# A change to a kernel

A Trainium2 kernel in raw Bass. Each change is traced through the code before it is run; then its result is given, and at the end why.

## The inputs

From the reference program:

~~~python
D_MODEL = 1024
BATCH = 1
SEQ = 1024
DEPTH = 1
D_MIX = D_MODEL
HEAD_DIM = 64
W_CONV = D_MIX // 4
W_SGU = D_MIX // 4
W_LRU = D_MIX // 2
H_CONV = W_CONV // HEAD_DIM
H_SGU = W_SGU // HEAD_DIM
H_LRU = W_LRU // HEAD_DIM
D_IN = 3 * W_CONV + 2 * W_SGU + 2 * W_LRU
CONV_A_WIDTH = 3
CONV_C_WIDTH = 4
CHUNK = 128
RGLRU_C = 8.0
N_EXPERTS = 32
TOP_K = 4
D_FF_EXPERT = D_MODEL
SWIGLU_LIMIT = 7.0
SWIGLU_ALPHA = 1.702
MOE_BLOCK = 128
N_MOD = 6
EPS = 1e-6
kernel_name = 'hybrid_conv_sgu_rglru_moe_adaln'
_drawn_inputs = setup_inputs
def setup_inputs(seed: int = 0) -> dict:
    key = jax.random.key(seed)
    ks = jax.random.split(key, 32)
    def nrm(k, shape, scale):
        return scale * jax.random.normal(k, shape, jnp.float32)
    u = jax.random.uniform(ks[16], (DEPTH, W_LRU), jnp.float32, minval=0.9, maxval=0.999)
    a0 = u ** (1.0 / RGLRU_C)
    rglru_lambda = jnp.log(a0) - jnp.log1p(-a0)
    return {
        'x': nrm(ks[0], (BATCH, SEQ, D_MODEL), 1.0),
        'c': nrm(ks[1], (BATCH, D_MODEL), 1.0),
        'norm1_g': 1.0 + nrm(ks[2], (DEPTH, D_MODEL), 0.02),
        'norm2_g': 1.0 + nrm(ks[3], (DEPTH, D_MODEL), 0.02),
        'w_ada': nrm(ks[4], (DEPTH, D_MODEL, N_MOD * D_MODEL), 0.2 * D_MODEL ** -0.5),
        'b_ada': nrm(ks[5], (DEPTH, N_MOD * D_MODEL), 0.02),
        'w_in': nrm(ks[6], (DEPTH, D_MODEL, D_IN), D_MODEL ** -0.5),
        'conv_a_w': nrm(ks[7], (DEPTH, CONV_A_WIDTH, W_CONV), CONV_A_WIDTH ** -0.5),
        'sgu_w': nrm(ks[8], (DEPTH, H_SGU, CHUNK, CHUNK), CHUNK ** -0.5),
        'sgu_b': 1.0 + nrm(ks[9], (DEPTH, H_SGU, CHUNK), 0.1),
        'sgu_ln_g': 1.0 + nrm(ks[10], (DEPTH, W_SGU), 0.02),
        'sgu_ln_b': nrm(ks[11], (DEPTH, W_SGU), 0.02),
        'conv_c_w': nrm(ks[12], (DEPTH, CONV_C_WIDTH, W_LRU), CONV_C_WIDTH ** -0.5),
        'conv_c_b': nrm(ks[13], (DEPTH, W_LRU), 0.02),
        'rglru_gate_w': nrm(ks[14], (DEPTH, 2, H_LRU, HEAD_DIM, HEAD_DIM), HEAD_DIM ** -0.5),
        'rglru_gate_b': nrm(ks[15], (DEPTH, 2, H_LRU, HEAD_DIM), 0.02),
        'rglru_lambda': rglru_lambda,
        'mix_norm_g': 1.0 + nrm(ks[17], (DEPTH, D_MIX), 0.02),
        'w_out': nrm(ks[18], (DEPTH, D_MIX, D_MODEL), D_MIX ** -0.5),
        'router_w': nrm(ks[19], (DEPTH, D_MODEL, N_EXPERTS), D_MODEL ** -0.5),
        'router_b': nrm(ks[20], (DEPTH, N_EXPERTS), 0.01),
        'expert_w1': nrm(ks[21], (DEPTH, N_EXPERTS, D_MODEL, 2 * D_FF_EXPERT), D_MODEL ** -0.5),
        'expert_b1': nrm(ks[22], (DEPTH, N_EXPERTS, 2 * D_FF_EXPERT), 0.01),
        'expert_w2': nrm(ks[23], (DEPTH, N_EXPERTS, D_FF_EXPERT, D_MODEL), D_FF_EXPERT ** -0.5),
        'expert_b2': nrm(ks[24], (DEPTH, N_EXPERTS, D_MODEL), 0.01),
        'final_norm_g': 1.0 + nrm(ks[25], (D_MODEL,), 0.02),
    }
def setup_inputs(seed=0):
    import zlib
    import numpy as np
    out = dict(_drawn_inputs(seed))
    spreads = {}
    factors = {'norm1_g': 7.444,
     'norm2_g': 5.266,
     'sgu_b': 5.975,
     'sgu_ln_g': 30.708,
     'sgu_ln_b': 33.997,
     'conv_c_b': 3.699,
     'rglru_gate_b': 8.0,
     'mix_norm_g': 8.0,
     'router_b': 7.367,
     'expert_b1': 25.751,
     'expert_b2': 64.0,
     'final_norm_g': 7.87}
    for name, (base, spread) in spreads.items():
        noise = np.random.default_rng([zlib.crc32(name.encode()), seed]).standard_normal(out[name].shape)
        drawn = base * np.exp(spread * noise) if base else spread * noise
        out[name] = __import__('jax').numpy.asarray(drawn.astype(out[name].dtype))
    for name, factor in factors.items():
        out[name] = (out[name] * factor).astype(out[name].dtype)
    return out
~~~

## The kernel

This version passes the check below. Parts that the changes do not touch are left out, as marked.

~~~python
import concourse.bass as bass
from concourse import mybir
from contextlib import ExitStack
P = 128
BANK = 512
def decoder_kernel(nc, x, c, norm1_g, norm2_g, w_ada, b_ada, w_in, conv_a_w, sgu_w, sgu_b, sgu_ln_g,
                   sgu_ln_b, conv_c_w, conv_c_b, gate_w, gate_b, lam, mix_g, w_out, router_w,
                   router_b, w1, b1, w2, b2, final_g, out):
    f32, f32r, bf16 = mybir.dt.float32, mybir.dt.float32r, mybir.dt.bfloat16
    i32, u32 = mybir.dt.int32, mybir.dt.uint32
    ALU, ACT, AX = mybir.AluOpType, mybir.ActivationFunctionType, mybir.AxisListType
    ds = bass.ds
    SEQ, D = x.shape[1], x.shape[2]
    TT, KT = SEQ // P, D // P
    E = router_w.shape[2]
    TOPK = 4
    FF = w2.shape[2]
    WC = conv_a_w.shape[2]
    WL = conv_c_w.shape[2]
    LJ, CJ = WL // P, WC // P
    NMOD = 6
    EPS = 1e-6
    LIMIT, ALPHA = 7.0, 1.702
    GELU_C, GELU_A = 0.7978845608028654, 0.044715
    PASS = 2 * P
    NPASS = E + SEQ * TOPK // PASS
    NBLK = 2 * (NPASS + 1)
    KU = KT // 2
    UNIT = KU * BANK
    PADROW = SEQ
    mod_d = nc.dram_tensor("mod_d", (NMOD * D,), f32, kind="Internal").ap()
# ... lines 32 to 37 left out
    pass_d = nc.dram_tensor("pass_d", (P, 2), i32, kind="Internal").ap()
    xf = x[0]
    outf = out[0]
    ctx = ExitStack()
    with ctx:
        def sb(name, shape, dt, where=ctx):
            return where.enter_context(nc.sbuf_tensor(name, shape, dt))
        def sem(name):
            return ctx.enter_context(nc.semaphore(name))
        rawA = sb("rawA", [P, 3, UNIT], f32)
        whi = sb("whi", [P, 3, KU, BANK], f32r)
        wlo = sb("wlo", [P, 3, KU, BANK], f32r)
# ... lines 50 to 56 stand in the diff
        wcur = sb("wcur", [P, 2], f32)
        xpad = sb("xpad", [P, 2], f32)
        mhalf = sb("mhalf", [P, TT], f32)
        front = ExitStack()
        hTh = sb("hTh", [P, KT, SEQ], f32r, front)
        hTl = sb("hTl", [P, KT, SEQ], f32r, front)
        yT = sb("yT", [P, KT, SEQ], f32, front)
        T = sb("T", [P, 5, SEQ], f32, front)
        ones = sb("ones", [P, P], f32, front)
        ccol = sb("ccol", [P, KT], f32, front)
# ... lines 67 to 69 left out
        lamc = sb("lamc", [P, LJ], f32, front)
        sp = sb("sp", [P, 6, LJ], f32, front)
        cw = sb("cw", [P, 4, LJ], f32, front)
        cb = sb("cb", [P, LJ], f32, front)
        caw = sb("caw", [P, 3, CJ], f32, front)
# ... lines 75 to 81 stand in the diff
        mv = sb("mv", [P, TT, 2], f32, front)
        ssq = sb("ssq", [P, KT, TT], f32, front)
        rg = sb("rg", [P, 3, TT], f32, front)
        modrow = sb("modrow", [1, 2, BANK], f32, front)
# ... lines 86 to 132 left out
        Wd = T[:, 2, 0:TT * E].rearrange("p (t e) -> p t e", e=E)
# ... lines 134 to 140 stand in the diff
        whi3 = sb("whi3", [P, KU, BANK], f32r, held)
        wlo3 = sb("wlo3", [P, KU, BANK], f32r, held)
# ... lines 143 to 154 left out
        last = ExitStack()
# ... lines 156 to 163 left out
        bk = [ctx.enter_context(nc.psum_tensor(f"bank{i}", [P, BANK], f32)) for i in range(8)]
# ... lines 165 to 180 stand in the diff
        s_h = sem("s_h")
        s_tp = sem("s_tp")
        s_thi = sem("s_thi")
        s_tlo = sem("s_tlo")
        s_hi = sem("s_hi")
        s_z = sem("s_z")
        s_ze = sem("s_ze")
        s_par = sem("s_par")
        s_lng = sem("s_lng")
        s_sgt = sem("s_sgt")
        s_sgc = sem("s_sgc")
        s_sa = sem("s_sa")
        s_sd = sem("s_sd")
        s_sp = sem("s_sp")
        s_sm = sem("s_sm")
# ... lines 196 to 211 left out
        s_x1 = [sem("s_x10"), sem("s_x11")]
# ... lines 213 to 272 left out
        f_a = sem("f_a")
# ... lines 274 to 280 stand in the diff
        TERMS = 9
# ... lines 282 to 296 stand in the diff
                return [(3 * WC, 2 * WC)]
            base = 3 * WC + 2 * WC
            if m[0] == "L":
                return [(base + WL + 2 * P * m[1], 2 * P), (base + 2 * P * m[1], 2 * P)]
            return [(WC * a + P * m[1], P) for a in range(3)]
        def raw_count(u):
# ... lines 303 to 311 stand in the diff
                groups += [(i, "tok", t) for t in range(TT)]
            elif m[0] == "L":
# ... lines 314 to 318 left out
        HS = SEQ // 2
# ... lines 320 to 344 left out
        def _(eng):
            small = 0
            def load(dst, src):
                nonlocal small
                eng.dma_start(dst, src).then_inc(s_small, 16)
                small += 16
# ... lines 351 to 357 stand in the diff
                    for s0, wd in columns(n):
                        src = w_in[0].rearrange("(k p) n -> p k n", p=P)[:, KU * h:KU * h + KU, s0:s0 + wd]
                        eng.dma_start(dst[:, :, at:at + wd], src).then_inc(s_raw[u % 3], 16)
                        at += wd
                else:
# ... lines 363 to 370 stand in the diff
                    load(gateW[64 * d:64 * d + 64, g, :, 64 * d:64 * d + 64],
# ... lines 372 to 377 left out
            load(cb[:, :], conv_c_b[0].rearrange("(j p) -> p j", p=P))
            for k in range(3):
# ... lines 380 to 411 stand in the diff
                for t in range(TT):
# ... lines 413 to 436 left out
            def w_unit(e, v):
                dst = (rawA if v % 6 < 3 else rawB)[:, v % 3, :].rearrange("p (k n) -> p k n", n=BANK)
                if v < 8:
                    ch, h = v // 2, v % 2
                    col = (ch % 2) * FF + (ch // 2) * BANK
                    w = w1[0, ds(e, 1)]
                else:
                    ch, h = (v - 8) % 2, (v - 8) // 2
                    col = ch * BANK
                    w = w2[0, ds(e, 1)]
                src = w.rearrange("a (k p) n -> p (a k) n", p=P)[:, KU * h:KU * h + KU, col:col + BANK]
                eng.dma_start(dst, src).then_inc(e_raw[v % 6], 16)
            def b1_chunk(e, ch):
# ... lines 450 to 456 stand in the diff
            for ch in range(2):
# ... lines 458 to 466 left out
            eng.dma_start(b2s, b2[0]).then_inc(s_b2, 16)
# ... lines 468 to 474 stand in the diff
                          slot_d.rearrange("(p b) c -> p b c", p=P)).then_inc(s_tab, 16)
# ... lines 476 to 510 left out
        def _(pool):
            pool.memset(ident[:, :], 0.0).then_inc(s_const, 1)
            pool.memset(ones[:, :], 1.0).then_inc(s_const, 1)
            pool.memset(mhalf[:, :], -0.5).then_inc(s_const, 1)
# ... lines 515 to 529 stand in the diff
            pool.wait_ge(s_h0, TT)
            power(rs[:, :], mv[:, :, 1], 1.0, s_sp, 0, TT)
# ... lines 532 to 627 left out
        def _(act):
# ... lines 629 to 631 left out
            def hi_unit(i):
# ... lines 633 to 640 left out
                A(whi[:, i % 3].rearrange("p k n -> p (k n)"), rawA[:, u % 3, :], ACT.Copy).then_inc(s_hi, 1)
# ... lines 642 to 651 stand in the diff
                for what in POINTS[point]:
                    if what != "a":
# ... lines 654 to 695 stand in the diff
            Y = T[:, 0:2, :].rearrange("p a (t n) -> p (a t) n", n=WC)
            act.wait_ge(s_sd, 4 * N_S + 3 * TT + 2 + 4)
# ... lines 698 to 705 left out
            for j in range(LJ):
# ... lines 707 to 716 left out
                act.wait_ge(s_ze, q0 + 2)
                act.wait_ge(s_small, SMALL)
# ... lines 719 to 726 stand in the diff
                for h in range(2):
                    A(T[:, 0, half(h)], bk[4 + h][:, :], ACT.Tanh, scale=0.5, bias=gateBh[:, 0, j:j + 1]).then_inc(s_la, 1)
                act.wait_ge(s_la, N_LA * j + 3)
                A(T[:, 0, :], T[:, 0, :], ACT.Tanh, scale=sp[:, 5, j:j + 1], bias=sp[:, 5, j:j + 1]).then_inc(s_la, 1)
# ... lines 731 to 888 left out
            for t in range(TT):
# ... lines 890 to 892 left out
                A(fsq[:, :], fx[:, t % 3, :], ACT.Square, accum_out=fss[:, t:t + 1]).then_inc(f_a, 1)
        @block.vector
        def _(dve):
# ... lines 896 to 962 stand in the diff
                ins.then_inc(s_par, 1)
                par += 1
                dve.wait_ge(s_par, par)
# ... lines 966 to 974 left out
            plink(V.tensor_scalar(sp[:, 5, :], lamc[:, :], -1.0, 0.0, ALU.mult, ALU.max))
            plink(V.scalar_tensor_tensor(sp[:, 5, :], sp[:, 4, :], 2.0, sp[:, 5, :], ALU.mult, ALU.add))
# ... lines 977 to 1049 stand in the diff
                def link(ins):
                    nonlocal ld
                    ins.then_inc(s_ld, 1)
# ... lines 1053 to 1055 left out
                dve.wait_ge(s_la, la + 1)
# ... lines 1057 to 1064 stand in the diff
                link(V.tensor_scalar(T[:, 1, :], T[:, 0, :], 1.0, None, ALU.add))
# ... lines 1066 to 1109 left out
            for i in range(2 * TT):
# ... lines 1111 to 1125 left out
                if i >= 2:
                    dve.wait_ge(s_x1[i % 2], 16 * (i // 2))
# ... lines 1128 to 1134 stand in the diff
            def logits(t):
# ... lines 1136 to 1319 left out
        def _(pe):
# ... lines 1321 to 1337 stand in the diff
                for i, ((ah, al), (bh, bl)) in enumerate(pairs):
                    mm(dst, ah, bh, start=i == 0, stop=False)
# ... lines 1340 to 1368 stand in the diff
                    pairs = [((hTh[:, k, tok_at(b)], hTl[:, k, tok_at(b)]), (wh(k), wl(k))) for k in range(KT)]
                else:
                    c0 = slice(P * a, P * a + P)
# ... lines 1372 to 1381 stand in the diff
            pe.wait_ge(s_sd, 4 * N_S + 3 * TT + 2)
            pe.wait_ge(s_sgc, 2)
            V_ = yT[:, 2 * CJ + 2:2 * CJ + 4, :].rearrange("p a (t n) -> p (a t) n", n=WC)
            for h in range(4):
                mm(bk[4 + h][:, :], sgW[:, h, :], V_[:, :, 64 * h:64 * h + 64], start=True, stop=True).then_inc(s_sm, 1)
            Y = T[:, 0:2, :].rearrange("p a (t n) -> p (a t) n", n=WC)
# ... lines 1388 to 1405 left out
            def squares(tile):
                for t in range(TT):
                    last = mm(bk[4][:, t:t + 1], T[:, tile, tok_at(t)], ones[:, 0:1], start=True, stop=True)
                last.then_inc(s_ls, 1)
            q = TT + 3
            for j in range(LJ):
                q0 = first_group[1] + 4 * j
                while q < q0 + 4:
# ... lines 1414 to 1421 stand in the diff
                pe.wait_ge(s_la, N_LA * j + 10)
# ... lines 1423 to 1428 stand in the diff
                pe.wait_ge(s_ca, N_CA * j + 2)
# ... lines 1430 to 1436 stand in the diff
                        pe.wait_ge(s_yl, KT)
                        pe.wait_ge(s_ze, len(groups))
                        pe.wait_ge(s_adac, len(ADA))
# ... lines 1440 to 1575 left out
def kernel(**inputs):
# ... lines 1577 to 1582 left out
    for name in _INS:
        a = _np.ascontiguousarray(inputs[name])
        arrays[f"in_{name}_dram"] = a
        args.append(nc.dram_tensor(f"in_{name}_dram", a.shape, _mybir.dt.from_np(a.dtype), kind="ExternalInput").ap())
    for i, (shape, dtype) in enumerate(_OUTS):
        dt = _mybir.dt.from_np(_np.dtype(dtype))
        args.append(nc.dram_tensor(f"out_{i}_dram", shape, dt, kind="ExternalOutput").ap())
# ... lines 1590 to 1593 left out
~~~

## The check

Each version is built for the chip and then run in the instruction-level simulator with its race detector on. The run must end, and the outputs must be finite and agree with the reference within bounds. A version can fail by a data race, a semaphore race, a deadlock, NaN or inf, wrong values, a read of memory that it has not written, or a refusal by the build. The simulator fills memory that was never written with NaN and refuses most reads of bytes that still belong to an earlier tile. The race detector takes semaphore waits and drains, with what follows from them, as order. Queue order serves between TensorE's matmuls and transposes, except in the row-tile case below; on another engine it does not order a compute instruction's write after an earlier compute instruction's read, whatever the distance. It also counts as data races, when nothing orders them, two engines on one PSUM bank and 32-partition quadrant, reads included; two matmuls from different row tiles of one tiling mode into one bank and quadrant; and two Pool instructions in which different Q7 cores both read or both write the same 16 partitions, the cores being counted from each operand's start partition. A wait on an engine's compute instruction covers its earlier compute instructions. Most reads of SBUF or PSUM bytes last written under another tensor's name are refused, padding included.

## Change 1, to the kernel above

~~~diff
--- before.py
+++ after.py
@@ -50,7 +50,7 @@
         ident = sb("ident", [P, P], f32)
         idx_tab = sb("idx_tab", [P, NBLK], u32)
         wgt_tab = sb("wgt_tab", [P, NBLK], f32)
-        pass_tab = sb("pass_tab", [1, 2 * P], i32)
+        pass_tab = sb("pass_tab", [1, NBLK], i32)
         tiny = sb("tiny", [P, 3], f32)
         idx_g = sb("idx_g", [P, 2], u32)
         idx_s = sb("idx_s", [P, 2], u32)
@@ -75,7 +75,8 @@
         mixg = sb("mixg", [P, KT], f32, front)
         sgW = sb("sgW", [P, 4, P], f32, front)
         sgB = sb("sgB", [P, 4], f32, front)
-        acc = sb("acc", [P, BANK], f32, front)
+        acc = sb("acc", [P, 2, BANK], f32, front)
+        brows = sb("brows", [NMOD * D // BANK, BANK], f32, front)
         ss = sb("ss", [P, TT], f32, front)
         rs = sb("rs", [P, TT], f32, front)
         bnst = sb("bnst", [P, TT, 6], f32, front)
@@ -134,7 +135,10 @@
         init_tab = T[:, 2, 512:512 + 2 * NBLK].bitcast(i32).rearrange("p (b c) -> p b c", c=2)
         b2s = T[0:E, 0, :]
         stage = T[:, 4, :].rearrange("p (a n) -> p a n", a=2)
-        lng = T[:, 4, 0:2 * WC].rearrange("p (a n) -> p a n", a=2)
+        lng = yT[:, 2, 0:2 * WC].rearrange("p (a n) -> p a n", a=2)
+        x_slot = lambda t: T[:, 0, :] if t == 4 else yT[:, (4 + t if t < 4 else t - 1), :]
+        Z_AT = (T[:, 1, :], T[:, 0, :], T[:, 2, :], T[:, 1, :])
+        W_AT = (yT[:, 3, :], T[:, 4, :], T[:, 3, :], yT[:, 3, :])
         front.close()
         held = ExitStack()
         rawB = sb("rawB", [P, 3, UNIT], f32, held)
@@ -165,16 +169,17 @@
         s_const = sem("s_const")
         s_small = sem("s_small")
         s_raw = [sem(f"s_raw{i}") for i in range(3)]
+        s_ccol = sem("s_ccol")
+        s_brows = sem("s_brows")
         s_used = sem("s_used")
+        s_usede = sem("s_usede")
         s_adap = sem("s_adap")
         s_adam = sem("s_adam")
         s_adac = sem("s_adac")
-        s_adab = sem("s_adab")
         s_adad = [sem("s_adad0"), sem("s_adad1")]
-        s_brow = [sem("s_brow0"), sem("s_brow1")]
         s_bc = sem("s_bc")
         s_A = sem("s_A")
-        s_x = [sem("s_x0"), sem("s_x1")]
+        s_x = [sem(f"s_x{i}") for i in range(5)]
         s_sq = sem("s_sq")
         s_rp = sem("s_rp")
         s_h0 = sem("s_h0")
@@ -274,7 +279,7 @@
         f_p = sem("f_p")
         f_o = [sem(f"f_o{i}") for i in range(3)]
         e_end = sem("e_end")
-        SMALL = 16 * 19
+        SMALL = 16 * 18
         N_S, N_LD, N_LA, N_CD, N_CA = 5, 14, 11, 4, 3
         R_MASK, R_WD, R_RANK, R_SLOT, R_PASS = 7, 12, 24, 33, 44
         POOL_UNITS = (5, 10)
@@ -282,15 +287,21 @@
         PAR_DONE = 2 + 5 + (TERMS - 1) + 5
         ZEROED = 3
         MIX = ["S"] + [("L", j) for j in range(LJ // 2)] + [("C", j) for j in range(CJ)]
-        order = [("ada", n, h) for n in range(4) for h in range(2)]
-        rest = [("ada", n, h) for n in range(4, NMOD * D // BANK) for h in range(2)]
-        for i, m in enumerate(MIX):
-            order += [("mix", i, h) for h in range(2)]
-            order += rest[4 * i:4 * i + 4] if i + 1 < len(MIX) else rest[4 * i:]
+        ada = lambda a, b: [("ada", n, h) for n in range(a, b) for h in range(2)]
+        mix = lambda i: [("mix", i, h) for h in range(2)]
+        order = ada(0, 3) + mix(0) + ada(3, 4) + mix(1) + ada(4, 6) + mix(2) + ada(6, 9) + mix(3) + ada(9, 12) + mix(4)
+        assert len(MIX) == 5 and NMOD * D // BANK == 12
         order += [("out", n, h) for n in range(2) for h in range(2)]
         split = [u for u in order if u[0] != "ada"]
         NF = len(order)
         ADA = [n for k, n, h in order if k == "ada" and h == 0]
+        NOW = 4
+        on_pe = lambda i: i % 2 == 1 or i >= NOW
+        freed = []
+        for k, n, h in order:
+            on = s_usede if k == "ada" and on_pe(n) else s_used
+            freed.append((on, 1 + sum(f[0] is on for f in freed)))
+        USED = sum(f[0] is s_used for f in freed)
         def columns(i):
             m = MIX[i]
             if m == "S":
@@ -303,9 +314,9 @@
             return 16 * sum(dmas(order[v]) for v in range(u % 3, u + 1, 3))
         def dmas(unit):
             return len(columns(unit[1])) if unit[0] == "mix" else 1
-        POINTS = {"start": ["a"] * 4 + [0, 1], "h": ["a"] * 2 + [2], "gating": [3],
-                  "mixing": ["a"] * 2 + [4], "lru1": [5] + ["a"] * 2 + [6], "lru3": [7] + ["a"] * 2 + [8],
-                  "conv0": [9, 10], "conv1": [11, 12], "out0": [13]}
+        POINTS = {"start": ["a"] * 3 + [0, 1] + ["a"], "h": [2], "gating": [3], "mixing": ["a"] * 2,
+                  "lru0": [4], "lru1": [5, "a"], "lru2": ["a"] * 2, "lru3": [6, 7, "a"],
+                  "conv0": ["a"] * 2 + [8, 9, 10], "conv1": [11, 12], "out0": [13]}
         groups = []
         for i, m in enumerate(MIX):
             if m == "S":
@@ -351,7 +362,7 @@
             def unit(u):
                 kind, n, h = order[u]
                 if u >= 3:
-                    eng.wait_ge(s_used, u - 2)
+                    eng.wait_ge(*freed[u - 3])
                 dst = rawA[:, u % 3, :].rearrange("p (k n) -> p k n", n=BANK)
                 if kind == "mix":
                     at = 0
@@ -363,8 +374,22 @@
                     w = (w_ada if kind == "ada" else w_out)[0].rearrange("(k p) n -> p k n", p=P)
                     eng.dma_start(dst, w[:, KU * h:KU * h + KU, BANK * n:BANK * n + BANK])\
                        .then_inc(s_raw[u % 3], 16)
-            load(ccol[:, :], c[0].rearrange("(k p) -> p k", p=P))
+            def x_tile(t):
+                if t >= 5:
+                    eng.wait_ge(s_h0, t - 4)
+                    eng.wait_ge(s_sq, t - 4)
+                eng.dma_start(x_slot(t), xf[P * t:P * t + P, :]).then_inc(s_x[t % 5], 16)
+            eng.dma_start(ccol[:, :], c[0].rearrange("(k p) -> p k", p=P)).then_inc(s_ccol, 16)
             for u in range(3):
+                unit(u)
+            eng.dma_start(brows[:, :], b_ada[0].rearrange("(i n) -> i n", n=BANK)).then_inc(s_brows, 16)
+            x_tile(0)
+            x_tile(1)
+            for u in range(3, 6):
+                unit(u)
+                x_tile(u - 1)
+            eng.dma_start(yT[:, 2, :], norm1_g[0:1, :].to_broadcast([P, D])).then_inc(s_bc, 16)
+            for u in range(6, 10):
                 unit(u)
             for d in range(2):
                 for g in range(2):
@@ -380,32 +405,19 @@
                 load(caw[:, k, :], conv_a_w[0, k].rearrange("(j p) -> p j", p=P))
             load(mixg[:, :], mix_g[0].rearrange("(j p) -> p j", p=P))
             load(sgB[:, :], sgu_b[0].rearrange("h t -> t h"))
-            load(yT[:, 3, 0:4 * P].rearrange("p (h s) -> p h s", s=P), sgu_w[0].rearrange("h t s -> t h s"))
+            load(sgW[:, :, :], sgu_w[0].rearrange("h t s -> t h s"))
             assert small == SMALL
-            for u in range(3, 8):
+            for t in range(5, TT):
+                x_tile(t)
+            eng.wait_ge(s_A, 1)
+            eng.dma_start(lng[:, 0, :], sgu_ln_g[0:1, :].to_broadcast([P, WC])).then_inc(s_lng, 16)
+            eng.dma_start(lng[:, 1, :], sgu_ln_b[0:1, :].to_broadcast([P, WC])).then_inc(s_lng, 16)
+            for u in range(10, NF):
                 unit(u)
-            eng.wait_ge(s_adad[0], 32)
-            eng.wait_ge(s_adad[1], 32)
-            eng.dma_start(yT[:, 0, :], mod_d[0:D].rearrange("(a n) -> a n", a=1).to_broadcast([P, D]))\
-               .then_inc(s_bc, 16)
-            eng.dma_start(yT[:, 1, :], mod_d[D:2 * D].rearrange("(a n) -> a n", a=1).to_broadcast([P, D]))\
-               .then_inc(s_bc, 16)
-            eng.dma_start(yT[:, 2, :], norm1_g[0:1, :].to_broadcast([P, D])).then_inc(s_bc, 16)
-            for u in range(8, NF):
-                unit(u)
-                if u == 10:
-                    for t in range(TT):
-                        if t >= 2:
-                            eng.wait_ge(s_h0, t - 1)
-                            eng.wait_ge(s_sq, t - 1)
-                        eng.dma_start(T[:, t % 2, :], xf[P * t:P * t + P, :]).then_inc(s_x[t % 2], 16)
-                    eng.wait_ge(s_sq, TT)
-                    eng.dma_start(lng[:, 0, :], sgu_ln_g[0:1, :].to_broadcast([P, WC])).then_inc(s_lng, 16)
-                    eng.dma_start(lng[:, 1, :], sgu_ln_b[0:1, :].to_broadcast([P, WC])).then_inc(s_lng, 16)
             eng.wait_ge(s_yl, KT)
             eng.wait_ge(s_ls, LJ + CJ)
-            eng.wait_ge(s_adad[0], 16 * (NMOD * D // BANK // 2))
-            eng.wait_ge(s_adad[1], 16 * (NMOD * D // BANK // 2))
+            for i in range(2):
+                eng.wait_ge(s_adad[i], 16 * ((len(ADA) - NOW) // 2))
             eng.dma_start(T[:, 4, :], mod_d[2 * D:3 * D].rearrange("(a n) -> a n", a=1).to_broadcast([P, D]))\
                .then_inc(s_bc2, 16)
             for n in range(2):
@@ -450,7 +462,7 @@
                 col = (ch % 2) * FF + (ch // 2) * BANK
                 eng.dma_start(b1s[:, ch % 2, :], b1[0, ds(e, 1), col:col + BANK].to_broadcast([P, BANK]))\
                    .then_inc(e_b1[ch % 2], 16)
-            eng.wait_ge(s_used, NF)
+            eng.wait_ge(s_used, USED)
             eng.wait_ge(s_o, 6 * TT)
             for v in range(6):
                 w_unit(0, v)
@@ -468,7 +480,7 @@
             eng.wait_ge(s_r, R_PASS)
             eng.dma_start(pass_d, pcoli).then_inc(s_pt, 16)
             eng.wait_ge(s_pt, 16)
-            eng.dma_start(pass_tab[0:1, :], pass_d.rearrange("p c -> (p c)").rearrange("(a n) -> a n", a=1))\
+            eng.dma_start(pass_tab[0:1, :], pass_d[0:NPASS + 1, :].rearrange("p c -> (p c)").rearrange("(a n) -> a n", a=1))\
                .then_inc(s_ptl, 16)
             eng.wait_ge(s_scat, 16 * TT * TOPK)
             eng.dma_start(T[:, 3, 0:2 * NBLK].bitcast(i32).rearrange("p (b c) -> p b c", c=2),
@@ -515,15 +527,17 @@
             pool.wait_ge(s_const, 3)
             pool.affine_select(out=ident[:, :], in_=ident[:, :], compare_op=ALU.not_equal, fill=1.0,
                                base=0, pattern=[[-1, P]], channel_multiplier=1).then_inc(s_const, 1)
-            pool.wait_ge(s_small, SMALL)
-            sg = yT[:, 3, 0:4 * P].rearrange("p (h s) -> p h s", s=P)
-            pool.affine_select(out=sg, in_=sg, compare_op=ALU.is_ge, fill=0.0, base=0,
-                               pattern=[[0, 4], [-1, P]], channel_multiplier=1).then_inc(s_const, 1)
             def power(dst, src, scale, done, step, n, e=1):
                 pool.tensor_scalar(dst, src, scale, EPS, ALU.mult, ALU.add).then_inc(done, 1)
                 pool.wait_ge(done, step + 1)
                 pool.tensor_tensor(dst, dst, mhalf[:, 0:n], ALU.pow).then_inc(done, 1)
-            for t in range(TT):
+            for t in range(5):
+                pool.wait_ge(s_sq, t + 1)
+                power(rs[:, t:t + 1], ss[:, t:t + 1], 1.0 / D, s_rp, 2 * t, 1)
+            pool.wait_ge(s_small, SMALL)
+            pool.affine_select(out=sgW[:, :, :], in_=sgW[:, :, :], compare_op=ALU.is_ge, fill=0.0, base=0,
+                               pattern=[[0, 4], [-1, P]], channel_multiplier=1).then_inc(s_const, 1)
+            for t in range(5, TT):
                 pool.wait_ge(s_sq, t + 1)
                 power(rs[:, t:t + 1], ss[:, t:t + 1], 1.0 / D, s_rp, 2 * t, 1)
             pool.wait_ge(s_sd, 4 * N_S + 2 * TT)
@@ -642,10 +656,6 @@
             def copy_group(q, dst):
                 act.wait_ge(s_z, q + 1)
                 A(dst, bk[q % 3][:, :], ACT.Copy).then_inc(s_ze, 1)
-            act.wait_ge(s_par, 2)
-            A(sp[:, 1, :], sp[:, 0, :], ACT.Exp, scale=-1.0).then_inc(s_sgc, 1)
-            act.wait_ge(s_sgt, 1)
-            A(sgW[:, :, :].rearrange("p h t -> p (h t)"), bk[7][:, :], ACT.Copy).then_inc(s_sgc, 1)
             rows = 0
             def stream(point):
                 nonlocal rows
@@ -654,42 +664,65 @@
                         hi_unit(what)
                         continue
                     i, rows = rows, rows + 1
-                    col = slice(BANK * ADA[i], BANK * ADA[i] + BANK)
-                    if i >= 1:
-                        act.wait_ge(s_adad[(i - 1) % 2], 16 * ((i - 1) // 2 + 1))
-                    act.dma_start(modrow[0:1, 1, :], b_ada[0:1, col]).then_inc(s_brow[i % 2], 16)
                     act.wait_ge(s_adam, i + 1)
-                    A(modrow[0:1, 0, :], bk[3][0:1, :], ACT.Copy).then_inc(s_adac, 1)
-                    act.wait_ge(s_adab, i + 1)
-                    act.dma_start(mod_d[col].rearrange("(a n) -> a n", a=1), modrow[0:1, 0, :])\
-                       .then_inc(s_adad[i % 2], 16)
+                    if i < NOW:
+                        A(yT[:, i // 2, half(i % 2)], bk[i][:, :], ACT.Copy).then_inc(s_adac, 1)
+                        continue
+                    n = i - NOW
+                    if n >= 2:
+                        act.wait_ge(s_adad[n % 2], 16 * (n // 2))
+                    A(modrow[0:1, n % 2, :], bk[3][0:1, :], ACT.Copy).then_inc(s_adac, 1)
+                    act.wait_ge(s_adac, i + 1)
+                    act.dma_start(mod_d[BANK * ADA[i]:BANK * ADA[i] + BANK].rearrange("(a n) -> a n", a=1),
+                                  modrow[0:1, n % 2, :]).then_inc(s_adad[n % 2], 16)
+            def square(t):
+                act.wait_ge(s_x[t % 5], 16 * (t // 5 + 1))
+                if t:
+                    act.wait_ge(s_sq, t)
+                A(T[:, 4, :], x_slot(t), ACT.Square, accum_out=ss[:, t:t + 1]).then_inc(s_sq, 1)
+            square(0)
+            square(1)
             stream("start")
-            for t in range(TT + 1):
-                if t < TT:
-                    act.wait_ge(s_x[t % 2], 16 * (t // 2 + 1))
-                    if t:
-                        act.wait_ge(s_sq, t)
-                    A(T[:, 4, :], T[:, t % 2, :], ACT.Square, accum_out=ss[:, t:t + 1]).then_inc(s_sq, 1)
-                if t >= 1:
+            for t in range(2, 5):
+                square(t)
+            def z_token(t):
+                if t == 2:
+                    act.wait_ge(s_h0, 5)
+                    act.wait_ge(s_sq, 5)
+                if t == 4:
+                    act.wait_ge(s_tp, 2 * TT)
+                if t == 6:
+                    act.wait_ge(s_sd, N_S)
+                copy_group(t, Z_AT[t // 2][:, BANK * (t % 2):BANK * (t % 2) + BANK])
+            for t in range(TT + 2):
+                if 1 <= t <= TT:
                     for h in range(2):
                         q = 2 * (t - 1) + h
                         act.wait_ge(s_tp, q + 1)
                         A(hTh[:, 4 * h:4 * h + 4, tok_at(t - 1)],
                           bk[4 + q % 4][:, :].rearrange("p (k s) -> p k s", s=P), ACT.Copy).then_inc(s_thi, 1)
+                if 5 <= t + 3 < TT:
+                    square(t + 3)
+                if 3 <= t < TT + 1:
+                    z_token(t - 3)
             stream("h")
+            act.wait_ge(s_par, 2)
+            A(sp[:, 1, :], sp[:, 0, :], ACT.Exp, scale=-1.0).then_inc(s_sgc, 1)
             for b in range(TT // 2):
-                z, w = 2 * (b % 2), 2 * (b % 2) + 1
+                if b == 1:
+                    act.wait_ge(s_sq, TT)
+                if b == 2:
+                    act.wait_ge(s_tp, 2 * TT)
+                if b == 3:
+                    for t in (6, 7):
+                        z_token(t)
+                act.wait_ge(s_ze, 2 * b + 2)
+                A(W_AT[b], Z_AT[b], ACT.Square).then_inc(s_sa, 1)
                 if b == 0:
-                    act.wait_ge(s_h0, TT)
-                    act.wait_ge(s_tp, 2 * TT)
-                if b >= 2:
-                    act.wait_ge(s_sd, N_S * (b - 1))
-                for t in (2 * b, 2 * b + 1):
-                    copy_group(t, T[:, z, BANK * (t % 2):BANK * (t % 2) + BANK])
-                act.wait_ge(s_ze, 2 * b + 2)
-                A(T[:, w, :], T[:, z, :], ACT.Square).then_inc(s_sa, 1)
+                    act.wait_ge(s_sgt, 1)
+                    A(sgW[:, :, :].rearrange("p h t -> p (h t)"), bk[7][:, :], ACT.Copy).then_inc(s_sgc, 1)
                 act.wait_ge(s_sd, N_S * b + 2)
-                A(T[:, w, :], T[:, w, :], ACT.Tanh, scale=GELU_C).then_inc(s_sa, 1)
+                A(W_AT[b], W_AT[b], ACT.Tanh, scale=GELU_C).then_inc(s_sa, 1)
                 if b == 2:
                     stream("gating")
             stream("mixing")
@@ -719,8 +752,7 @@
                 if j:
                     act.wait_ge(s_lg, 2 * j)
                 A(T[:, 1, :], T[:, 0, :], ACT.Identity, scale=cw[:, 3, j:j + 1], bias=cb[:, j:j + 1]).then_inc(s_la, 1)
-                if j % 2:
-                    stream(f"lru{j}")
+                stream(f"lru{j}")
                 act.wait_ge(s_ld, N_LD * j + 3)
                 act.wait_ge(s_par, PAR_DONE)
                 act.wait_ge(s_lg, 2 * j + 1)
@@ -896,67 +928,119 @@
             V = nc.vector
             half = lambda h: slice(HS * h, HS * h + HS)
             tok_at = lambda t: slice(P * t, P * t + P)
-            used = 0
             lows = 0
+            sums = 0
             adap = 0
-            def lo_unit():
-                nonlocal used, lows
-                assert order[used][0] != "ada", order[used]
-                dve.wait_ge(s_hi, lows + 1)
-                V.tensor_tensor(wlo[:, lows % 3].rearrange("p k n -> p (k n)"), rawA[:, used % 3, :],
-                                whi[:, lows % 3].rearrange("p k n -> p (k n)").bitcast(f32),
-                                ALU.subtract).then_inc(s_used, 1)
-                used += 1
-                lows += 1
             def ada_sum(i):
-                nonlocal used, adap
-                if i == 0:
-                    dve.wait_ge(s_small, SMALL)
-                else:
-                    dve.wait_ge(s_adam, i)
+                nonlocal adap
+                dst = acc[:, i // 2, :]
                 for h in range(2):
-                    assert order[used] == ("ada", ADA[i], h), (order[used], i, h)
-                    dve.wait_ge(s_raw[used % 3], raw_count(used))
+                    u = order.index(("ada", ADA[i], h))
+                    dve.wait_ge(s_raw[u % 3], raw_count(u))
                     for k in range(KU):
-                        w = rawA[:, used % 3, BANK * k:BANK * k + BANK]
+                        w = rawA[:, u % 3, BANK * k:BANK * k + BANK]
                         ck = ccol[:, KU * h + k:KU * h + k + 1]
                         if h == 0 and k == 0:
-                            ins = V.tensor_scalar(acc[:, :], w, ck, None, ALU.mult)
+                            ins = V.tensor_scalar(dst, w, ck, None, ALU.mult)
                         else:
                             if k:
                                 dve.wait_ge(s_adap, adap)
                             else:
-                                dve.wait_ge(s_used, used)
-                            ins = V.scalar_tensor_tensor(acc[:, :], w, ck, acc[:, :], ALU.mult, ALU.add)
+                                dve.wait_ge(s_used, freed[u - 1][1])
+                            ins = V.scalar_tensor_tensor(dst, w, ck, dst, ALU.mult, ALU.add)
                         if k < KU - 1:
                             ins.then_inc(s_adap, 1)
                             adap += 1
                     ins.then_inc(s_used, 1)
-                    used += 1
-            def ada_bias(i):
-                dve.wait_ge(s_adac, i + 1)
-                dve.wait_ge(s_brow[i % 2], 16 * (i // 2 + 1))
-                V.tensor_tensor(modrow[0:1, 0, :], modrow[0:1, 0, :], modrow[0:1, 1, :], ALU.add).then_inc(s_adab, 1)
-            sums = 0
             def stream(point):
-                nonlocal sums
-                due = None
-                for what in POINTS[point] + [None]:
+                nonlocal lows, sums
+                for what in POINTS[point]:
                     if what == "a":
-                        ada_sum(sums)
-                    if due is not None:
-                        ada_bias(due)
-                        due = None
-                    if what == "a":
-                        due, sums = sums, sums + 1
-                    elif what is not None:
-                        assert what == lows
-                        lo_unit()
+                        if not on_pe(sums):
+                            ada_sum(sums)
+                        sums += 1
+                        continue
+                    assert what == lows
+                    dve.wait_ge(s_hi, lows + 1)
+                    V.tensor_tensor(wlo[:, lows % 3].rearrange("p k n -> p (k n)"), rawA[:, order.index(split[lows]) % 3, :],
+                                    whi[:, lows % 3].rearrange("p k n -> p (k n)").bitcast(f32),
+                                    ALU.subtract).then_inc(s_used, 1)
+                    lows += 1
             V.memset(gateW[0:64, :, :, 64:P], 0.0)
             V.memset(gateW[64:P, :, :, 0:64], 0.0).then_inc(s_par, 1)
-            dve.wait_ge(s_small, SMALL)
-            V.scalar_tensor_tensor(sp[:, 0, :], lamc[:, :], -1.0, lamc[:, :], ALU.mult, ALU.max).then_inc(s_par, 1)
+            dve.wait_ge(s_ccol, 16)
             stream("start")
+            dve.wait_ge(s_bc, 16)
+            dve.wait_ge(s_adac, NOW)
+            V.scalar_tensor_tensor(yT[:, 1, :], yT[:, 1, :], 1.0, yT[:, 2, :], ALU.add, ALU.mult).then_inc(s_A, 1)
+            dve.wait_ge(s_A, 1)
+            def h_low(t):
+                for h in range(2):
+                    q = 2 * t + h
+                    dve.wait_ge(s_thi, q + 1)
+                    V.tensor_tensor(hTl[:, 4 * h:4 * h + 4, tok_at(t)], bk[4 + q % 4][:, :].rearrange("p (k s) -> p k s", s=P),
+                                    hTh[:, 4 * h:4 * h + 4, tok_at(t)].bitcast(f32), ALU.subtract).then_inc(s_tlo, 1)
+            for t in range(TT):
+                dve.wait_ge(s_rp, 2 * t + 2)
+                dve.wait_ge(s_x[t % 5], 16 * (t // 5 + 1))
+                if t >= 2:
+                    dve.wait_ge(s_tp, 2 * (t - 2) + 2)
+                V.scalar_tensor_tensor(T[:, 2 + t % 2, :], x_slot(t), rs[:, t:t + 1], yT[:, 1, :],
+                                       ALU.mult, ALU.mult).then_inc(s_h0, 1)
+                dve.wait_ge(s_h0, t + 1)
+                V.tensor_tensor(T[:, 2 + t % 2, :], T[:, 2 + t % 2, :], yT[:, 0, :], ALU.add).then_inc(s_h, 1)
+                if t >= 1:
+                    h_low(t - 1)
+                if t == 3:
+                    dve.wait_ge(s_small, SMALL)
+                    V.scalar_tensor_tensor(sp[:, 0, :], lamc[:, :], -1.0, lamc[:, :], ALU.mult, ALU.max).then_inc(s_par, 1)
+            h_low(TT - 1)
+            stream("h")
+            U_ = yT[:, 2 * CJ:2 * CJ + 2, :].rearrange("p a (t n) -> p (a t) n", n=WC)
+            V_ = yT[:, 2 * CJ + 2:2 * CJ + 4, :].rearrange("p a (t n) -> p (a t) n", n=WC)
+            sd = 0
+            def slink(ins):
+                nonlocal sd
+                ins.then_inc(s_sd, 1)
+                sd += 1
+                dve.wait_ge(s_sd, sd)
+            for b in range(TT // 2):
+                z, w = Z_AT[b], W_AT[b]
+                dve.wait_ge(s_sa, 2 * b + 1)
+                slink(V.tensor_scalar(w, w, GELU_A, 1.0, ALU.mult, ALU.add))
+                slink(V.tensor_tensor(w, w, z, ALU.mult))
+                dve.wait_ge(s_sa, 2 * b + 2)
+                slink(V.scalar_tensor_tensor(w, w, 1.0, z, ALU.add, ALU.mult))
+                g = w.rearrange("p (t n) -> p t n", n=2 * WC)
+                slink(V.tensor_scalar(U_[:, 2 * b:2 * b + 2, :], g[:, :, 0:WC], 0.5, None, ALU.mult))
+                slink(V.tensor_scalar(V_[:, 2 * b:2 * b + 2, :], g[:, :, WC:2 * WC], 0.5, None, ALU.mult))
+                if b == 2:
+                    stream("gating")
+            stream("mixing")
+            for t in range(TT):
+                V.bn_stats(bnst[:, t, :], V_[:, t, :]).then_inc(s_sd, 1)
+            sd += TT
+            for t in range(TT):
+                dve.wait_ge(s_sd, sd)
+                V.bn_aggr(mv[:, t, :], bnst[:, t, :]).then_inc(s_sd, 1)
+            sd += TT
+            dve.wait_ge(s_sp, 2)
+            for t in range(TT):
+                V.tensor_scalar(V_[:, t, :], V_[:, t, :], mv[:, t, 0:1], rs[:, t:t + 1], ALU.subtract,
+                                ALU.mult).then_inc(s_sd, 1)
+            sd += TT
+            dve.wait_ge(s_sd, sd)
+            dve.wait_ge(s_lng, 32)
+            slink(V.tensor_tensor(V_, V_, lng[:, 0:1, :].to_broadcast([P, TT, WC]), ALU.mult))
+            slink(V.tensor_tensor(V_, V_, lng[:, 1:2, :].to_broadcast([P, TT, WC]), ALU.add))
+            assert sd == 4 * N_S + 3 * TT + 2
+            Y = T[:, 0:2, :].rearrange("p a (t n) -> p (a t) n", n=WC)
+            for h in range(4):
+                dve.wait_ge(s_sm, h + 1)
+                V.scalar_tensor_tensor(Y[:, :, 64 * h:64 * h + 64], bk[4 + h][:, :].rearrange("p (t n) -> p t n", n=64),
+                                       sgB[:, h:h + 1], U_[:, :, 64 * h:64 * h + 64], ALU.add,
+                                       ALU.mult).then_inc(s_sd, 1)
+            sd += 4
             par = 2
             def plink(ins):
                 nonlocal par
@@ -977,73 +1061,6 @@
             plink(V.tensor_scalar(sp[:, 5, :], sp[:, 5, :], 2.0, None, ALU.mult))
             plink(V.tensor_scalar(gateBh[:, :, :], gateB[:, :, :], 0.5, None, ALU.mult))
             assert par == PAR_DONE, par
-            dve.wait_ge(s_bc, 48)
-            V.scalar_tensor_tensor(yT[:, 1, :], yT[:, 1, :], 1.0, yT[:, 2, :], ALU.add, ALU.mult).then_inc(s_A, 1)
-            dve.wait_ge(s_A, 1)
-            def h_low(t):
-                for h in range(2):
-                    q = 2 * t + h
-                    dve.wait_ge(s_thi, q + 1)
-                    V.tensor_tensor(hTl[:, 4 * h:4 * h + 4, tok_at(t)], bk[4 + q % 4][:, :].rearrange("p (k s) -> p k s", s=P),
-                                    hTh[:, 4 * h:4 * h + 4, tok_at(t)].bitcast(f32), ALU.subtract).then_inc(s_tlo, 1)
-            for t in range(TT):
-                dve.wait_ge(s_rp, 2 * t + 2)
-                dve.wait_ge(s_x[t % 2], 16 * (t // 2 + 1))
-                if t >= 2:
-                    dve.wait_ge(s_tp, 2 * (t - 2) + 2)
-                V.scalar_tensor_tensor(T[:, 2 + t % 2, :], T[:, t % 2, :], rs[:, t:t + 1], yT[:, 1, :],
-                                       ALU.mult, ALU.mult).then_inc(s_h0, 1)
-                dve.wait_ge(s_h0, t + 1)
-                V.tensor_tensor(T[:, 2 + t % 2, :], T[:, 2 + t % 2, :], yT[:, 0, :], ALU.add).then_inc(s_h, 1)
-                if t >= 1:
-                    h_low(t - 1)
-            h_low(TT - 1)
-            stream("h")
-            U_ = yT[:, 2 * CJ:2 * CJ + 2, :].rearrange("p a (t n) -> p (a t) n", n=WC)
-            V_ = yT[:, 2 * CJ + 2:2 * CJ + 4, :].rearrange("p a (t n) -> p (a t) n", n=WC)
-            sd = 0
-            def slink(ins):
-                nonlocal sd
-                ins.then_inc(s_sd, 1)
-                sd += 1
-                dve.wait_ge(s_sd, sd)
-            for b in range(TT // 2):
-                z, w = 2 * (b % 2), 2 * (b % 2) + 1
-                dve.wait_ge(s_sa, 2 * b + 1)
-                slink(V.tensor_scalar(T[:, w, :], T[:, w, :], GELU_A, 1.0, ALU.mult, ALU.add))
-                slink(V.tensor_tensor(T[:, w, :], T[:, w, :], T[:, z, :], ALU.mult))
-                dve.wait_ge(s_sa, 2 * b + 2)
-                slink(V.scalar_tensor_tensor(T[:, w, :], T[:, w, :], 1.0, T[:, z, :], ALU.add, ALU.mult))
-                g = T[:, w, :].rearrange("p (t n) -> p t n", n=2 * WC)
-                slink(V.tensor_scalar(U_[:, 2 * b:2 * b + 2, :], g[:, :, 0:WC], 0.5, None, ALU.mult))
-                slink(V.tensor_scalar(V_[:, 2 * b:2 * b + 2, :], g[:, :, WC:2 * WC], 0.5, None, ALU.mult))
-                if b == 2:
-                    stream("gating")
-            stream("mixing")
-            for t in range(TT):
-                V.bn_stats(bnst[:, t, :], V_[:, t, :]).then_inc(s_sd, 1)
-            sd += TT
-            for t in range(TT):
-                dve.wait_ge(s_sd, sd)
-                V.bn_aggr(mv[:, t, :], bnst[:, t, :]).then_inc(s_sd, 1)
-            sd += TT
-            dve.wait_ge(s_sp, 2)
-            for t in range(TT):
-                V.tensor_scalar(V_[:, t, :], V_[:, t, :], mv[:, t, 0:1], rs[:, t:t + 1], ALU.subtract,
-                                ALU.mult).then_inc(s_sd, 1)
-            sd += TT
-            dve.wait_ge(s_sd, sd)
-            dve.wait_ge(s_lng, 32)
-            slink(V.tensor_tensor(V_, V_, lng[:, 0:1, :].to_broadcast([P, TT, WC]), ALU.mult))
-            slink(V.tensor_tensor(V_, V_, lng[:, 1:2, :].to_broadcast([P, TT, WC]), ALU.add))
-            assert sd == 4 * N_S + 3 * TT + 2
-            Y = T[:, 0:2, :].rearrange("p a (t n) -> p (a t) n", n=WC)
-            for h in range(4):
-                dve.wait_ge(s_sm, h + 1)
-                V.scalar_tensor_tensor(Y[:, :, 64 * h:64 * h + 64], bk[4 + h][:, :].rearrange("p (t n) -> p t n", n=64),
-                                       sgB[:, h:h + 1], U_[:, :, 64 * h:64 * h + 64], ALU.add,
-                                       ALU.mult).then_inc(s_sd, 1)
-            sd += 4
             N = SEQ
             for j in range(LJ):
                 ld = N_LD * j
@@ -1057,8 +1074,7 @@
                 for k in (1, 2, 3):
                     link(V.scalar_tensor_tensor(T[:, 1, k:N], T[:, 0, 0:N - k], cw[:, 3 - k, j:j + 1], T[:, 1, k:N],
                                                 ALU.mult, ALU.add))
-                if j % 2:
-                    stream(f"lru{j}")
+                stream(f"lru{j}")
                 dve.wait_ge(s_la, la + 6)
                 link(V.scalar_tensor_tensor(T[:, 2, :], T[:, 2, :], 1.0, T[:, 1, :], ALU.add, ALU.mult))
                 dve.wait_ge(s_lg, 2 * j + 2)
@@ -1128,7 +1144,7 @@
                 olink(V.tensor_tensor(T[:, i % 2, BANK:2 * BANK], tt, T[:, 2 + i % 2, 0:BANK], ALU.add))
                 if i == TT - 1:
                     stream("out0")
-            assert used == NF
+            assert lows == len(split)
             dve.wait_ge(s_bc2, 16 * 6)
             V.scalar_tensor_tensor(yT[:, 1, :], yT[:, 1, :], 1.0, yT[:, 2, :], ALU.add, ALU.mult).then_inc(s_A2, 1)
             dve.wait_ge(s_A2, 1)
@@ -1321,17 +1337,34 @@
             mm = nc.tensor.matmul
             tok_at = lambda t: slice(P * t, P * t + P)
             half = lambda h: slice(HS * h, HS * h + HS)
-            sums = 0
             ada_unit = [u for u, o in enumerate(order) if o[0] == "ada" and o[2] == 1]
             split_unit = [u for u, o in enumerate(order) if o[0] != "ada"]
+            sums = NOW
+            def channel_sum(i):
+                m = P if i < NOW else 1
+                for h in range(2):
+                    u = ada_unit[i] + h - 1
+                    pe.wait_ge(s_raw[u % 3], raw_count(u))
+                    for k in range(KU):
+                        ck = ccol[:, KU * h + k:KU * h + k + 1]
+                        last = mm(bk[min(i, 3)][0:m, :], ck.to_broadcast([P, m]), rawA[:, u % 3, BANK * k:BANK * k + BANK],
+                                  start=h == 0 and k == 0, stop=False)
+                    last.then_inc(s_usede, 1)
+            def finish_sum(i):
+                m = P if i < NOW else 1
+                dst, n = bk[min(i, 3)][0:m, :], ADA[i]
+                if not on_pe(i):
+                    pe.wait_ge(*freed[ada_unit[i]])
+                    mm(dst, ones[:, 0:m], acc[:, i // 2, :], start=True, stop=False)
+                mm(dst, ident[0:NMOD * D // BANK, n:n + 1].to_broadcast([NMOD * D // BANK, m]), brows[:, :],
+                   start=False, stop=True).then_inc(s_adam, 1)
             def stream(point):
                 nonlocal sums
                 for what in POINTS[point]:
                     if what == "a":
-                        pe.wait_ge(s_used, ada_unit[sums] + 1)
-                        if sums:
-                            pe.wait_ge(s_adac, sums)
-                        mm(bk[3][:, :], ones[:, :], acc[:, :], start=True, stop=True).then_inc(s_adam, 1)
+                        pe.wait_ge(s_adac, sums)
+                        channel_sum(sums)
+                        finish_sum(sums)
                         sums += 1
             def three(dst, pairs):
                 last = None
@@ -1340,29 +1373,13 @@
                     mm(dst, ah, bl, start=False, stop=False)
                     last = mm(dst, al, bh, start=False, stop=i == len(pairs) - 1)
                 return last
-            pe.wait_ge(s_const, 5)
-            for h in range(4):
-                last = nc.tensor.transpose(bk[7][:, P * h:P * h + P], yT[:, 3, P * h:P * h + P], ident[:, :])
-            last.then_inc(s_sgt, 1)
-            stream("start")
-            pe.wait_ge(s_sgc, 2)
-            for t in range(TT):
-                pe.wait_ge(s_h, t + 1)
-                for hf in range(2):
-                    q = 2 * t + hf
-                    if q >= 4:
-                        pe.wait_ge(s_tlo, q - 3)
-                    for k in range(4):
-                        last = nc.tensor.transpose(bk[4 + q % 4][:, P * k:P * k + P],
-                                                   T[:, 2 + t % 2, P * (4 * hf + k):P * (4 * hf + k) + P], ident[:, :])
-                    last.then_inc(s_tp, 1)
             def group(q):
                 i, a, b = groups[q]
                 u = 2 * i
                 wh = lambda k: whi[:, (u + k // KU) % 3, k % KU]
                 wl = lambda k: wlo[:, (u + k // KU) % 3, k % KU]
                 if q == first_group[i]:
-                    pe.wait_ge(s_used, split_unit[u + 1] + 1)
+                    pe.wait_ge(*freed[split_unit[u + 1]])
                 if q >= 3:
                     pe.wait_ge(s_ze, q - 2)
                 if a == "tok":
@@ -1372,10 +1389,34 @@
                     pairs = [((wh(k)[:, c0], wl(k)[:, c0]), (hTh[:, k, half(b)], hTl[:, k, half(b)]))
                              for k in range(KT)]
                 three(bk[q % 3][:, :], pairs).then_inc(s_z, 1)
+            pe.wait_ge(s_const, 4)
+            pe.wait_ge(s_ccol, 16)
+            pe.wait_ge(s_brows, 16)
+            channel_sum(1)
+            for i in range(3):
+                finish_sum(i)
+            channel_sum(3)
+            finish_sum(3)
+            for t in range(TT + 1):
+                if t < TT:
+                    pe.wait_ge(s_h, t + 1)
+                    for hf in range(2):
+                        q = 2 * t + hf
+                        if q >= 4:
+                            pe.wait_ge(s_tlo, q - 3)
+                        for k in range(4):
+                            last = nc.tensor.transpose(bk[4 + q % 4][:, P * k:P * k + P],
+                                                       T[:, 2 + t % 2, P * (4 * hf + k):P * (4 * hf + k) + P], ident[:, :])
+                        last.then_inc(s_tp, 1)
+                if t >= 1:
+                    pe.wait_ge(s_tlo, 2 * t)
+                    group(t - 1)
+            pe.wait_ge(s_const, 5)
+            for h in range(4):
+                last = nc.tensor.transpose(bk[7][:, P * h:P * h + P], sgW[:, h, :], ident[:, :])
+            last.then_inc(s_sgt, 1)
             stream("h")
-            pe.wait_ge(s_tlo, 2 * TT)
-            for q in range(TT + 1):
-                group(q)
+            group(TT)
             stream("mixing")
             group(TT + 1)
             group(TT + 2)
@@ -1414,8 +1455,7 @@
                     group(q)
                     q += 1
                 gates(j)
-                if j % 2:
-                    stream(f"lru{j}")
+                stream(f"lru{j}")
                 while q < q0 + 7:
                     group(q)
                     q += 1
@@ -1423,6 +1463,10 @@
                 squares(3)
             for j in range(CJ):
                 q0 = first_group[1 + LJ // 2 + j]
+                while q < q0 + 6:
+                    group(q)
+                    q += 1
+                stream(f"conv{j}")
                 while q < min(q0 + 9, len(groups)):
                     group(q)
                     q += 1
@@ -1430,7 +1474,7 @@
                 squares(4)
             for n in range(2):
                 u = 2 * (len(MIX) + n)
-                pe.wait_ge(s_used, split_unit[u + 1] + 1)
+                pe.wait_ge(*freed[split_unit[u + 1]])
                 for t in range(TT):
                     i = n * TT + t
                     if i == 0:
~~~

### Trace

1. Hunks, in order.
- `pass_tab` shrinks to NBLK words. `acc` doubles and `brows` [12,512] is new. `lng` moves to yT 2, and `x_slot`, `Z_AT`, `W_AT` are new.
- Semaphores: `s_ccol`, `s_brows`, `s_usede` and five `s_x` arrive; `s_adab` and `s_brow` go. SMALL becomes 18 loads.
- `order`, `freed` and `POINTS` are rebuilt.
- SP: x tiles, norm1_g and units interleave, and the mod_d reads for shift and scale go.
- Pool: five `power` calls precede the sgW mask, which now works in `sgW`.
- ACT: rows 0-3 copy from banks 0-3 into yT 0/1; squares 0-4 move ahead of the transpose loop, and z copies join it.
- DVE: only sums 0 and 2 remain; the `par` chain moves after Y.
- PE: channel sums, bias matmul, and groups interleaved with transposes.

2. Space. rawA, whi, wlo take 73728 bytes. The resident small tensors (ident, three 392-byte tables, others) take 1764, giving 75492. hTh, hTl, yT add 98304 and T 20480, giving 194276. ones and ccol add 544. The left-out lines 67-69 must hold gateW, gateB, gateBh, about 4160: 198980. lamc to mixg add 248, sgW 2048, sgB 16, acc 4096, brows 2048, ss to rg 672, modrow 4096: 212204. The limit is about 208 KiB. Rounding small tensors to 32 bytes adds about 244, so 212448 fits. Lines 86-132 are left out.

3. Unit order. Units 0-5 are ada 0-2, 6-7 mix 0, 8-9 ada 3, 10-11 mix 1, 12-15 ada 4-5, 16-17 mix 2, 18-23 ada 6-8, 24-25 mix 3, 26-31 ada 9-11, 32-33 mix 4, 34-37 out. `POINTS` reads a0 a1 a2 0 1 a3 | 2 | 3 | a4 a5 | 4 | 5 a6 | a7 a8 | 6 7 a9 | a10 a11 8 9 10 | 11 12 | 13: the same order. `s_used` is raised by DVE alone (u0,u1→1,2; u4,u5→3,4; split units 5..18 = USED), `s_usede` by PE alone (u2,u3→1,2; u8,u9→3,4). Each `freed` count therefore has one source in program order. A split unit's `s_used` also follows `s_hi`, so ACT's read of rawA is covered.

4. Ada rows. PE: `channel_sum(1)` opens bank 1; `finish_sum(0)` waits s_used ≥ 2 and opens bank 0; `finish_sum(1)` closes bank 1; bank 2 waits s_used ≥ 4; sum 3 uses bank 3. No two open groups share a bank. The bias operand `ident[0:12, n:n+1]` broadcast against `brows` gives row n; both are ready by `s_const` 4 and `s_brows` 16. K = 12 and K = 128 both begin at row 0, and both are TensorE writes in program order. A zero-step stationary column is an ordinary free-dim step.

5. In `ada_sum`, each accumulation waits for its predecessor: `s_adap` for k>0, and at h=1, k=0 `freed[u - 1][1]` = 1 for sum 0 and 3 for sum 2. `acc` slots 0 and 1 are never reused. Could group 0 overwrite bank 0 before ACT copied it, as q<3 has no wait? PE waits `s_h` ≥ 1 first; DVE reaches that only past `dve.wait_ge(s_adac, NOW)`. Closed.

6. Later rows use bank 3, partition 0. PE waits `s_adac, sums`. Row n=2 on ACT waits s_adad[0] ≥ 16, n=7 waits s_adad[1] ≥ 48, and SP finally waits 64 on each: eight rows. mod_d below 2D is no longer written; its printed reads begin at 2D, and the expert-half shift and scale lie above that.

7. x tiles. Tiles 0-3 sit in yT 4-7, 4 in T 0, 5-7 in yT 4-6. Tile 5 waits s_h0 ≥ 1 and s_sq ≥ 1, so tile 0 is finished by both readers; tile 7 waits 3. s_x[0] then rises to 32, after its 16-waits. Square scratch T 4 is ordered by `s_sq`. norm1_g in yT 2 is read before `s_A`, which the `lng` DMA waits for.

8. Startup cycle? SP reaches the small loads after unit 9, which needs s_used 5, low unit 0. That needs hi 0 (u6, freed by s_usede 2) and ada 2 on DVE. Nothing there waits on SMALL: Pool does five powers first, and DVE's SMALL wait comes at t=3. Tile 5 follows the loads. Closed.

9. Transpose loop. PE t=1: transposes of tile 1, then s_tlo ≥ 2, group 0. DVE supplies low(0) after h(1), ACT thi(0) at its t=1. Middle: group 3 at PE t=4 needs s_ze 1, which ACT gives at t=3. z_token(4) at ACT t=7 waits s_tp 16: PE's tile 7 transposes precede group 6 and need s_tlo 12, low(5), whose thi(5) ACT gave at t=6; group 5 before them needs s_ze 3, token 2 at ACT t=5. Last: group 7 needs s_ze 5, group 8 needs 6, and tokens 0-5 are in the loop. No cycle.

10. z and w buffers. Tokens 0,1 go to the unused T 1. Tokens 2,3 go to T 0 after s_h0 5 and s_sq 5 release x tile 4. Tokens 4,5 go to T 2 after all transposes. Tokens 6,7 go to T 1 after s_sd ≥ 5, which follows s_sa and therefore ACT's own Square read. W: yT 3 is free, T 4 waits `s_sq, TT`, T 3 follows s_tp 16, and yT 3 returns after b=0 is finished. U_/V_ overwrite yT 4-7 after s_sa ≥ 1, behind every ACT square, and DVE's own reads are waited through s_h0.

11. lng and Y. yT 2 is read at the two `lng` multiplies; the later ACT stage waits s_sd past them and Y. sgW: DMA, Pool mask (const 5), PE transpose to bank 7 after s_tlo 16, ACT writes back after s_sgt, PE waits s_sgc 2. ACT's Exp waits s_par 2, raised at DVE t=3. ACT waits `PAR_DONE` before the gates, and DVE completes that chain ahead of the LRU loop.

12. Gating and LRU. Low 3 at b=2 needs hi 3, whose slot was mix 0's; groups 0-7 end with five copies, so group 8 can follow while tokens 6,7 wait for b=3. At lru0 hi 4 needs groups 0-7; at lru1 hi 5 needs groups 8-15, issued before gates(1). Sums a7, a8 need u17, low 5, done at lru1. PE streams after gates(j), and DVE has its three links before its own stream, so ACT's wait on s_adam resolves.

13. conv0. Is PE late for a10, a11? It first issues groups to 29, needing s_ze 27. ACT's place for this stream is left out; the old list had hi 9 there, which overwrites mix 3's slot and so, given a slot-reuse wait in the left-out part of `hi_unit`, also needed group 29. The demand is unchanged. The new inner loop exists so that the sums follow. Groups 30+ then wait for low 9, after the sums in every engine's list.

14. pass_d[0:49] flattens to 98 words, equal to pass_tab; its readers are left out. SP waits USED = 18 before reusing rawA; earlier `freed` waits cover the PE sums.

15. No fault is found. The riskiest access is the z copy into T 2 while transposes may still read staging, closed by `act.wait_ge(s_tp, 2 * TT)`. Residual doubt lies in the tight space and the left-out ACT conv lines. The forecast is a pass.

Verdict before the run: it passes the check (chance of passing: 85 in 100).

### Result

The version passed the check.

## Why change 1 passed

A near version deadlocked:

~~~text
DeadlockException: Deadlock detected!
simulate(): machine quiescent with 13 timeline(s) still parked — deadlock:
  Core 0: ACT waits for SP, SP waits for PE, PE waits for DVE, DVE waits for ACT.
  The program has branches, so an instruction said to be still to come may never run.
  Core 0: ACT is stuck at I-1054 (Activation, kernel.py:656): s_raw2 (Sem104) is 64 and must be >= 96. SP I-116 (DMACopy, kernel.py:372) would add 16, but comes 1 instruction after I-114, where SP is stuck; 11 more instructions would add to it.
[cut]
~~~

From that version to this one:

~~~diff
--- before.py
+++ after.py
@@ -290,7 +290,6 @@
         ada = lambda a, b: [("ada", n, h) for n in range(a, b) for h in range(2)]
         mix = lambda i: [("mix", i, h) for h in range(2)]
-        order = ada(0, 3) + mix(0) + ada(3, 6) + mix(1) + ada(6, 9) + mix(2) + ada(9, NMOD * D // BANK)
-        for i in range(3, len(MIX)):
-            order += mix(i)
+        order = ada(0, 3) + mix(0) + ada(3, 4) + mix(1) + ada(4, 6) + mix(2) + ada(6, 9) + mix(3) + ada(9, 12) + mix(4)
+        assert len(MIX) == 5 and NMOD * D // BANK == 12
         order += [("out", n, h) for n in range(2) for h in range(2)]
         split = [u for u in order if u[0] != "ada"]
@@ -317,6 +316,6 @@
             return len(columns(unit[1])) if unit[0] == "mix" else 1
         POINTS = {"start": ["a"] * 3 + [0, 1] + ["a"], "h": [2], "gating": [3], "mixing": ["a"] * 2,
-                  "lru0": ["a"] * 2 + [4], "lru1": ["a", 5], "lru2": ["a"] * 2, "lru3": ["a", 6, 7],
-                  "conv0": [8, 9, 10], "conv1": [11, 12], "out0": [13]}
+                  "lru0": [4], "lru1": [5, "a"], "lru2": ["a"] * 2, "lru3": [6, 7, "a"],
+                  "conv0": ["a"] * 2 + [8, 9, 10], "conv1": [11, 12], "out0": [13]}
         groups = []
         for i, m in enumerate(MIX):
@@ -1465,4 +1464,8 @@
             for j in range(CJ):
                 q0 = first_group[1 + LJ // 2 + j]
+                while q < q0 + 6:
+                    group(q)
+                    q += 1
+                stream(f"conv{j}")
                 while q < min(q0 + 9, len(groups)):
                     group(q)
~~~

The easiest place to break is the SP load queue against the consumers' lists. `eng.wait_ge(*freed[u - 3])` lets SP run only three units ahead, in `order`, so `POINTS` must consume units in nearly that order. This rule comes from the code.

The line that keeps it is `order = ada(0, 3) + mix(0) + ada(3, 4) + mix(1) + ...`. Mix 1 is units 10 and 11, which wait for `freed[7]` (low 1) and `freed[8]` (row 3). Both are finished before `"h": [2]` and `"gating": [3]` need them.

The near version put `ada(3, 6)` ahead of `mix(1)`, making mix 1 units 14 and 15, while `"h": [2]` still preceded `"mixing": ["a"] * 2`. ACT stopped at the copy for unit 14: `s_raw2` had 64 from units 2, 5, 8 and 11 and needed 96, as an L unit has two DMAs. Unit 13 needs `freed[10]`, PE's sum of row 4, so SP's stop is likely that wait. PE reaches that sum only after `group(TT)`, which needs DVE's low 3. DVE needs ACT's high part, still at unit 14. That is the printed cycle ACT, SP, PE, DVE.

On a chip. No chip run of this version is shown, and a pass in the simulator leaves that open.

The trace in hindsight. The forecast was right. Step 3 decided it: units 10 and 11 are mix 1, and `POINTS` reads in the same sequence as `order`. Steps 8, 9 and 12 close the remaining cross-engine waits, and recounting them agrees. Step 11 has one slip: of the two `lng` operations only the first is a multiply and the second is an add, which leaves its ordering argument unchanged. Step 2 rested on the left-out gate tensors and an assumed rounding, step 13 on the left-out ACT conv stream and `hi_unit` wait, and step 14 on unseen readers of `pass_tab`. The pass settles the space, the conv0 order and the readers for the build and simulator. Step 15 called the copy into T 2 the riskiest access; the near run shows the load order to be the place that broke.

To carry over. When units stream through a three-slot ring in one fixed order and several engines consume them at named points, check that each point's list asks for units in load order, and that a unit needed early does not sit behind one whose consumer runs later.
